# A change to a kernel

A Trainium2 kernel in raw Bass. Each change is traced through the code before it is run; then its result is given, and at the end why.

## The inputs

From the reference program:

~~~python
D_MODEL = 1024
BATCH = 1
SEQ = 512
DEPTH = 2
PLE_DIM = 256
N_A = DEPTH // 2
N_B = DEPTH - N_A
SB_HEAD_DIM = 64
SB_HEADS = D_MODEL // SB_HEAD_DIM
SB_WIDTH = SB_HEADS * SB_HEAD_DIM
DIFF_QK_DIM = 64
DIFF_V_DIM = 2 * DIFF_QK_DIM
DIFF_HEADS = D_MODEL // DIFF_V_DIM
DIFF_QK_WIDTH = DIFF_HEADS * DIFF_QK_DIM
DIFF_WIDTH = DIFF_HEADS * DIFF_V_DIM
N_BUCKETS = 32
MAX_DISTANCE = 128
BLOCK_Q = 128
EPS = 1e-6
NEG_INF = -1e30
kernel_name = "yoco_stickbreak_diffattn_hybrid"
_drawn_inputs = setup_inputs
def setup_inputs(seed: int = 0) -> dict:
    key = jax.random.key(seed)
    ks = jax.random.split(key, 18)
    def nrm(k, shape, scale):
        return jax.random.normal(k, shape, jnp.float32) * scale
    def gain(k, shape):
        return 1.0 + 0.02 * jax.random.normal(k, shape, jnp.float32)
    fan = D_MODEL ** -0.5
    return {
        "x": nrm(ks[0], (BATCH, SEQ, D_MODEL), 1.0),
        "p": nrm(ks[1], (DEPTH, BATCH, SEQ, PLE_DIM), 1.0),
        "attn_norm": gain(ks[2], (DEPTH, D_MODEL)),
        "w_in_a": nrm(ks[3], (N_A, D_MODEL, 4 * SB_WIDTH), fan),
        "w_out_a": nrm(ks[4], (N_A, SB_WIDTH, D_MODEL), SB_WIDTH ** -0.5),
        "kv_norm": gain(ks[5], (D_MODEL,)),
        "w_kv": nrm(ks[6], (D_MODEL, 2 * DIFF_QK_WIDTH + DIFF_WIDTH), fan),
        "w_q_b": nrm(ks[7], (N_B, D_MODEL, 2 * DIFF_QK_WIDTH + DIFF_WIDTH), fan),
        "diff_lambda": nrm(ks[8], (N_B, 4, DIFF_QK_DIM), 0.1),
        "diff_subln": gain(ks[9], (N_B, DIFF_V_DIM)),
        "w_out_b": nrm(ks[10], (N_B, DIFF_WIDTH, D_MODEL), DIFF_WIDTH ** -0.5),
        "rel_bias": nrm(ks[11], (N_BUCKETS, DIFF_HEADS), 0.5),
        "ple_norm": gain(ks[12], (DEPTH, D_MODEL)),
        "w_ple_proj": nrm(ks[13], (DEPTH, PLE_DIM, D_MODEL), PLE_DIM ** -0.5),
        "w_ple_gate": nrm(ks[14], (DEPTH, D_MODEL, D_MODEL), fan),
        "final_norm": gain(ks[15], (D_MODEL,)),
    }
def setup_inputs(seed=0):
    import zlib
    import numpy as np
    out = dict(_drawn_inputs(seed))
    spreads = {}
    factors = {'attn_norm': 3.943,
     'kv_norm': 6.016,
     'diff_subln': 25.184,
     'ple_norm': 41.932,
     'final_norm': 8.164}
    for name, (base, spread) in spreads.items():
        noise = np.random.default_rng([zlib.crc32(name.encode()), seed]).standard_normal(out[name].shape)
        drawn = base * np.exp(spread * noise) if base else spread * noise
        out[name] = __import__('jax').numpy.asarray(drawn.astype(out[name].dtype))
    for name, factor in factors.items():
        out[name] = (out[name] * factor).astype(out[name].dtype)
    return out
~~~

## The kernel

This version passes the check below. Parts that the changes do not touch are left out, as marked.

~~~python
from contextlib import ExitStack
import math
import numpy as np
import concourse.bass as bass
from concourse import mybir
F32 = mybir.dt.float32
F32R = mybir.dt.float32r
ALU = mybir.AluOpType
ACT = mybir.ActivationFunctionType
AX = mybir.AxisListType
D = 1024
S = 512
NT = D // 128
DP = 256
HEADS_A = 16
HEADS_B = 8
NB = 32
# ... lines 18 to 20 left out
UNIT = 1024
U_G, U_V, U_Q, U_O, U_P, U_T, U_LAYER = 0, 8, 16, 32, 40, 44, 52
R_G, R_Q, R_O, R_P, R_T, R_LAYER = 0, 8, 24, 32, 40, 48
UNITS = 2 * U_LAYER
BW = 640
GROUPS = [[(3, 0), (2, 128)], [(1, 0)], [(0, 0)]]
GCOLS = [384, 384, 512]
# ... lines 28 to 34 stand in the diff
        def sb(name, shape, dt=F32, where=ctx):
            return where.enter_context(nc.sbuf_tensor(name, shape, dt))
        def sem(name):
            return ctx.enter_context(nc.semaphore(name))
        bank = [ctx.enter_context(nc.psum_tensor(f"bank{i}", [128, 512], F32)) for i in range(8)]
        h = sb("h", [128, NT * S])
        ph = [sb(f"split{i}_hi", [128, NT * S], F32R) for i in range(2)]
        pl = [sb(f"split{i}_lo", [128, NT * S], F32R) for i in range(2)]
        gp = sb("gp", [128, NT * S])
        wf = sb("w_f32", [128, 2, UNIT])
        wh = sb("w_hi", [128, 4, UNIT], F32R)
        wl = sb("w_lo", [128, 4, UNIT], F32R)
        rms = sb("rms", [128, S])
        rmc = sb("rms_col", [128, 4])
        ssq = sb("ssq", [128, S])
        sq = sb("sq", [128, S])
        tmp = sb("tmp", [128, 2, S])
        ones = sb("ones", [128, 128])
# ... lines 53 to 58 left out
        tb = sb("table_sb", [NB + 1, HEADS_B])
        small = sb("small", [128, 16])
# ... lines 61 to 75 left out
        with tB:
            e1 = sb("e1", [128, 4, S], F32, tB)
            e2 = sb("e2", [128, 2, S], F32, tB)
            bt = sb("bias_tile", [128, 2, S], F32, tB)
            pth = sb("pt_hi", [128, 1280], F32R, tB)
            ptl = sb("pt_lo", [128, 1280], F32R, tB)
# ... lines 82 to 90 stand in the diff
        s_tb = sem("s_tb")
# ... lines 92 to 94 left out
        s_wl = sem("s_wl")
# ... lines 96 to 98 left out
        s_unit = sem("s_unit")
        s_ple = sem("s_ple")
        s_read = sem("s_read")
        s_vres = sem("s_vres")
        s_vh = sem("s_vh")
        s_vl = sem("s_vl")
        s_xh = sem("s_xh")
        s_xl = sem("s_xl")
        s_sq = sem("s_sq")
        s_ss = sem("s_ss")
# ... lines 109 to 123 left out
        s_we = sem("s_we")
# ... lines 125 to 128 left out
        s_og = sem("s_og")
        s_oh = sem("s_oh")
        s_ol = sem("s_ol")
        s_toh = sem("s_toh")
        s_brow = sem("s_brow")
        s_bst = sem("s_bst")
        s_bout = [sem(f"s_bout{i}") for i in range(2)]
        s_t0 = sem("s_t0")
        s_tb0 = sem("s_tb0")
# ... lines 138 to 147 left out
        s_ttr = sem("s_ttr")
# ... lines 149 to 165 left out
        def X(which, k, part=slice(0, S)):
            return which[:, k * S + part.start:k * S + part.stop]
        def tile(buf, k):
            return buf[:, k * S:(k + 1) * S] if isinstance(k, int) else buf[:, bass.ds(k * S, S)]
# ... lines 170 to 178 left out
        def gained(u):
            return u >= U_LAYER and u < U_LAYER + U_O
        block = ctx.enter_context(nc.Block())
        @block.sync
        def _(sp):
# ... lines 184 to 199 left out
            for i in range(2):
                sp.wait_ge(s_bout[i], 16 * (HEADS_B // 2))
        @block.tensor
        def _(pe):
            def mm3(out, lh, ll, rh, rl, start, stop, last=None):
# ... lines 205 to 213 stand in the diff
                if not isinstance(r, int) or r >= 2:
                    pe.wait_ge(s_read, r - 1)
            def unit(u, slot, which, r, ready=None):
                open_unit(u, slot, r)
                for k in range(NT):
                    if ready is not None:
                        pe.wait_ge(ready[0], ready[1] + k + 1)
                    last = product(slot, which, k, k == 0, k == NT - 1)
                last.then_inc(s_unit, 1)
            def stat(v):
                pe.wait_ge(s_ss, 9 * (v + 1))
                pe.matmul(bank[6][:, :], lhsT=ones[:, :], rhs=ssq[:, :], start=True, stop=True)
                for i in range(4):
# ... lines 227 to 247 stand in the diff
                par = (am // 6 + 0) % 2
                if am % 6 == 0:
                    pe.wait_ge(s_qk, P * 2)
                if not isinstance(a, int) or a >= 4:
                    pe.wait_ge(s_we, a - 3)
                qh, ql, kh, kl = aqk
                rows = slice(64 * hd, 64 * hd + 64)
                for n, (i, off) in enumerate(GROUPS[g]):
# ... lines 256 to 258 left out
                    last = mm3(o, kh[rows, par, kc], kl[rows, par, kc], qh[rows, par, qc], ql[rows, par, qc],
# ... lines 260 to 293 left out
            def block_a(P, Pm, dense, attend):
                a0 = P * 6 - 6 if isinstance(P, int) else P * 6 + (-6)
                u0 = P * 2 + U_Q
                for l in range(6):
# ... lines 298 to 303 left out
                    if dense and l < 4:
                        c = l // 2
                        slot = (2 * Pm + c) % 4
                        if l % 2 == 0:
                            open_unit(u0 + c, slot, P * 2 + (R_Q + c))
                        for k in range(4 * (l % 2), 4 * (l % 2) + 4):
                            last = product(slot, 0, k, k == 0, k == NT - 1)
# ... lines 311 to 317 stand in the diff
                with pe.Fori(0, 2) as it:
# ... lines 319 to 338 stand in the diff
                if a % 8 == 0:
                    pe.wait_ge(s_qk, 2 * HEADS_A // 2 + 4 * P)
                rows = slice(64 * (hd % 2), 64 * (hd % 2) + 64)
# ... lines 342 to 367 left out
            def head_b(hd):
                if hd > 0:
                    pe.wait_ge(s_on, hd)
                for j in (2, 3, 1, 0):
# ... lines 372 to 375 left out
                    last = mm3(bank[7][:, 128 * j:S], ph[1][:, v], pl[1][:, v],
                               pth[:, c:c + w], ptl[:, c:c + w], j == 2, True)
                last.then_inc(s_pv, 1)
            def head_stat(hd):
# ... lines 380 to 382 left out
                pe.matmul(bank[6][:, :], lhsT=ones[:, :], rhs=sq[:, :], start=True, stop=True).then_inc(s_nst, 1)
            def block_b(P):
                for l in range(8):
                    a = 8 * P + l - 8
# ... lines 387 to 393 stand in the diff
                            if k == 0:
                                open_unit(U_LAYER + U_Q + 4 * P + c, c, R_LAYER + R_Q + 4 * P + c)
                            last = product(c, 0, k, k == 0, k == NT - 1)
                            if k == NT - 1:
                                last.then_inc(s_unit, 1)
# ... lines 399 to 406 left out
            def gate_project(L):
# ... lines 408 to 444 stand in the diff
            values(0)
# ... lines 446 to 448 left out
            with pe.Fori(1, 4) as it:
                block_a(it * 2, 0, True, True)
# ... lines 451 to 458 stand in the diff
            rest(0)
            gate_project(1)
            values(1)
            pe.wait_ge(s_idn, 2)
# ... lines 463 to 470 stand in the diff
        @block.scalar
        def _(act):
            def split_hi(u, slot, gain):
                if gain:
                    act.wait_ge(s_wg, u + (1 - U_LAYER))
                elif isinstance(u, int):
                    act.wait_ge(s_wd[slot % 2], 16 * (u // 2) + 16)
                act.wait_ge(s_unit, u - 3) if not isinstance(u, int) or u > 3 else None
                act.activation(wh[:, slot, :], wf[:, slot % 2, :], ACT.Copy).then_inc(s_wh, 1)
# ... lines 480 to 508 left out
            def values(L):
                act.wait_ge(s_rms, 4 * L + 2)
                for half in range(2):
                    for j in range(4):
                        c = L * U_LAYER + U_V + j + 2
                        slot = (j + 2) % 4
                        if L == 1:
# ... lines 516 to 521 stand in the diff
                        if i < 3:
# ... lines 523 to 530 stand in the diff
                qh, ql, kh, kl = aqk
                last = isinstance(a, int) and a >= NGA
                if attend and not last:
# ... lines 534 to 578 left out
            def split_heads(L, p, done):
                act.wait_ge(s_unit, L * U_LAYER + U_O)
                act.wait_ge(s_og, done)
                act.activation(X(ph[0], p), tile(gp, p), ACT.Copy).then_inc(s_oh, 1)
            def out_project(L):
                v = 2 * L + 1
                def body(it):
                    for j in range(4):
# ... lines 587 to 604 stand in the diff
                act.wait_ge(s_p, 16 * (L + 1))
                act.activation(psplit[L][0][:, :, :], pstage[L][:, :, :], ACT.Copy).then_inc(s_pfh, 1)
            def embed_gate(L):
                for n in range(4):
                    u = L * U_LAYER + U_P + n
                    split_hi(u + 2, (u + 2) % 4, False)
                norm(2 * L + 1)
                act.preload_act_table(ACT.Sigmoid)
# ... lines 613 to 619 stand in the diff
                    act.wait_ge(s_hg, 8 * L + n + 1)
# ... lines 621 to 626 stand in the diff
                    if 2 <= hd < HEADS_B:
                        act.wait_ge(s_ttr, 8 * (hd - 1))
# ... lines 629 to 698 left out
            for l in range(6):
                slot_a(42 + l, (42 + l) % 12, 8, 0, l, False, True)
# ... lines 701 to 726 stand in the diff
                    slot_b(8 * P + l - 8)
# ... lines 728 to 748 left out
        def _(dve):
            def split_lo(u, slot):
                dve.wait_ge(s_wh, u + 1)
                dve.tensor_tensor(wl[:, slot, :], wf[:, slot % 2, :], wh[:, slot, :], ALU.subtract)\
                   .then_inc(s_wl, 1)
# ... lines 754 to 757 left out
            def stream_lo(v, k, gain):
# ... lines 759 to 762 left out
                else:
                    dve.scalar_tensor_tensor(out, src, gain, hi, ALU.mult, ALU.subtract).then_inc(s_xl, 1)
            def add_squares(v, k):
# ... lines 766 to 799 stand in the diff
                    dve.wait_ge(s_qh, P * 2 + (which + 1))
                    dve.scalar_tensor_tensor(dst[:, Pm, :], tmp[:, which, :], (0.125, 1.0)[which],
                                             hi[:, Pm, :], ALU.mult, ALU.subtract).then_inc(s_qk, 1)
# ... lines 803 to 838 left out
            def split_heads(L, p):
                dve.wait_ge(s_oh, NT * L + p + 1)
                dve.tensor_tensor(X(pl[0], p), tile(gp, p), X(ph[0], p), ALU.subtract).then_inc(s_ol, 1)
            def out_project(L):
                v = 2 * L + 1
                def body(it):
                    for j in range(4):
                        c = L * U_LAYER + U_O + j
                        k = it * 4 + j
# ... lines 848 to 887 stand in the diff
                    dve.wait_ge(s_gm, NT * L + n + 1)
# ... lines 889 to 895 stand in the diff
                dve.reciprocal(small[:, c + 6:c + 8], small[:, c + 4:c + 6]).then_inc(s_rc, 1)
                dve.wait_ge(s_rc, a + 1)
                dve.tensor_scalar(small[:, c + 7:c + 8], small[:, c + 7:c + 8], lam[:, 3:4], None, ALU.mult)\
                   .then_inc(s_nr, 1)
                dve.tensor_scalar(e1[:, a % 4, 0:w], e1[:, a % 4, 0:w], small[:, c + 6:c + 7], None, ALU.mult)\
                   .then_inc(s_e1n, 1)
                dve.wait_ge(s_nr, a + 1)
                dve.wait_ge(s_e1n, a + 1)
                dve.scalar_tensor_tensor(e1[:, a % 4, 0:w], e2[:, a % 2, 0:w], small[:, c + 7:c + 8],
                                         e1[:, a % 4, 0:w], ALU.mult, ALU.add).then_inc(s_pr, 1)
            def slot_b(a):
# ... lines 907 to 910 left out
                if 0 <= a < NSB:
# ... lines 912 to 919 left out
                    for side, buf in enumerate((e1[:, a % 4, 0:w], e2[:, a % 2, 0:w])):
                        dve.wait_ge(s_s, 2 * a + side + 1)
                        dve.tensor_tensor_reduce(buf, bank[2 + side][:, 0:w], bt[:, hd % 2, S - w:S], 1.0, -3e38,
                                                 ALU.add, ALU.max, small[:, c + side:c + side + 1])\
                           .then_inc(s_ttr, 1)
# ... lines 925 to 932 stand in the diff
                        b, c, w = COPIES[n]
# ... lines 934 to 946 stand in the diff
                        dve.scalar_tensor_tensor(bqk[c][1][:, P % 2, :], tmp[:, c % 2, :], (1.0, 0.125)[c // 2],
                                                 bqk[c][0][:, P % 2, :], ALU.mult, ALU.subtract)\
                           .then_inc(s_qk, 1)
            def weights_b(P, l):
                if P < 4 and l in Q_WEIGHTS:
                    u = U_LAYER + U_Q + 4 * P + Q_WEIGHTS.index(l) + 2
                    split_lo(u, u % 4)
            dve.memset(tb[NB:NB + 1, :], NEG).then_inc(s_tb0, 1)
            dve.wait_ge(s_trf, 2)
# ... lines 956 to 963 stand in the diff
            dve.wait_ge(s_lam, 1)
            dve.tensor_reduce(lam[:, 0:2], lpp, AX.X, ALU.add).then_inc(s_lam, 1)
            dve.tensor_scalar(sub[:, :], sub[:, :], 1.0 - LAM_INIT, None, ALU.mult).then_inc(s_lam, 1)
            dve.wait_ge(s_cst, 16)
            split_lo(0, 0)
            dve.wait_ge(s_idn, 2)
# ... lines 970 to 978 stand in the diff
            block_a(1, 1, True, True)
            with dve.Fori(1, 4) as it:
# ... lines 981 to 1026 left out
        def _(pool):
            pool.memset(ones[:, :], 1.0).then_inc(s_trf, 1)
# ... lines 1029 to 1033 left out
            pool.memset(trif[:, :], 0.0).then_inc(s_idn, 1)
# ... lines 1035 to 1040 stand in the diff
                    pool.tensor_copy(dst[:, slot, :, :], view[:, :, bass.ds(n * 128, 128)]).then_inc(s_vp, 1)
            def pair_columns(P, Pm):
# ... lines 1043 to 1049 stand in the diff
                pair_columns(it * 2, 0)
                pair_columns(it * 2 + 1, 1)
            def gain(u, g, per):
                k0 = 0 if per == 128 else 2 * (u % 4)
                t = wf[:, u % 2, :].rearrange("p (k c) -> p k c", c=per)
                n = UNIT // per
                pool.wait_ge(s_wd[u % 2], 16 * (u // 2) + 16)
                col = gn[:, g * NT + k0:g * NT + k0 + n].rearrange("p (k o) -> p k o", o=1).to_broadcast([128, n, per])
                pool.tensor_tensor(t, t, col, ALU.mult).then_inc(s_wg, 1)
            def gate_head(a):
# ... lines 1060 to 1066 stand in the diff
                if n < 4:
                    for m in range(2 * n, 2 * n + 2):
# ... lines 1069 to 1071 left out
                        pool.tensor_scalar(tile(gp, m), tile(gp, m), sub[:, 0:1], None, ALU.mult).then_inc(s_silc, 1)
# ... lines 1073 to 1079 stand in the diff
                    if P < 4 and l in Q_WEIGHTS and q_units:
                        gain(*q_units.pop(0), 128)
                    if a >= 10 and a % 4 == 2:
                        gate_head(a)
# ... lines 1084 to 1089 stand in the diff
    nf = np.maximum(n, 1).astype(np.float32)
    half = NB // 2
    large = half + (np.log(nf / half) / np.float32(math.log(128 / half)) * (NB - half)).astype(np.int32)
    b = np.where(n < half, n, np.minimum(large, NB - 1))
    rows = np.zeros((NB + 1, BW), np.float32)
# ... lines 1095 to 1112 left out
    units = np.concatenate([
        cols(w_in[:, 3 * D:]), slabs(w_in[:, 2 * D:3 * D]),
        woven(cols(w_in[:, :D]), cols(w_in[:, D:2 * D])),
        cols(w_oa), pairs(w_ple_proj[0]), cols(w_ple_gate[0]),
        cols(w_qb[:, D:]), slabs(w_kv[:, D:]),
        woven(cols(w_kv[:, :512]), cols(w_kv[:, 512:D]), cols(w_qb[:, :512]), cols(w_qb[:, 512:D])),
# ... lines 1119 to 1133 left out
    scratch = nc.dram_tensor("bias_rows", (HEADS_B, 128, BW), F32, kind="Internal").ap()
# ... lines 1135 to 1138 left out
~~~

## The check

Each version is built for the chip and then run in the instruction-level simulator with its race detector on. The run must end, and the outputs must be finite and agree with the reference within bounds. A version can fail by a data race, a semaphore race, a deadlock, NaN or inf, wrong values, a read of memory that it has not written, or a refusal by the build. The simulator fills memory that was never written with NaN and refuses most reads of bytes that still belong to an earlier tile.

## Change 1, to the kernel above

~~~diff
--- before.py
+++ after.py
@@ -28,7 +28,11 @@
 NGA = 3 * HEADS_A
 NSB = 4 * HEADS_B
 Q_TILES = [0, 5, 10, 16, 21, 26, 30, 32, 32]
-Q_READ, Q_HI, Q_LO, Q_WEIGHTS = (2, 3, 5, 6.5), (2.5, 3.5, 5.5, 7), (3, 4, 6, 7.5), (0, 2, 3, 5)
+Q_READ, Q_HI, Q_LO, Q_WEIGHTS = (2, 3, 5, 6.25), (2.5, 3.5, 5.5, 6.5), (3, 4, 6, 7), (0, 2, 3, 5)
+G_BANKS = [2, 3, 4, 5]
+V_BANKS = [[6, 7, 0, 1], [2, 3, 6, 7]]
+O_BANKS = [0, 1, 2, 3]
+P_BANKS = [6, 7, 0, 1]
 COPIES = [(6, 1024, 256), (5, 512, 512), (4, 0, 512)]
 def build(nc, xT, pT, w_units, gains, subln, lamp, table, onehot, scratch, outT):
     with ExitStack() as ctx:
@@ -82,9 +86,10 @@
             bqk = [[sb(f"b_{n}{q}", [128, 2, S], F32R, tB) for q in "hl"] for n in ("k1", "k2", "q1", "q2")]
         pstage = [asp, e2]
         psplit = [(aqk[0], aqk[1]), (bqk[0][0], bqk[0][1])]
-        oh = gp[0:NB + 1, 0:BW]
-        toh = gp[0:NB + 1, 1024:1024 + BW]
-        brow = [gp[:, 2048:2048 + BW], gp[:, 3072:3072 + BW]]
+        e1_flat, e2_flat = e1[:, :, :].rearrange("p a n -> p (a n)"), e2[:, :, :].rearrange("p a n -> p (a n)")
+        oh = e1_flat[0:NB + 1, 0:BW]
+        toh = e1_flat[0:NB + 1, BW:2 * BW]
+        brow = [e1_flat[:, 2 * BW:3 * BW], e2_flat[:, 0:BW]]
         s_x = [sem(f"s_x{i}") for i in range(4)]
         s_cst = sem("s_cst")
         s_lp = sem("s_lp")
@@ -205,9 +210,9 @@
                 pe.matmul(out, lhsT=lh, rhs=rh, start=start, stop=False, skip_group_check=True)
                 pe.matmul(out, lhsT=lh, rhs=rl, start=False, stop=False, skip_group_check=True)
                 return pe.matmul(out, lhsT=ll, rhs=rh, start=False, stop=stop, skip_group_check=True)
-            def product(slot, which, k, start, stop):
+            def product(slot, which, k, start, stop, b=None):
                 c = slice(128 * k, 128 * k + 128)
-                return mm3(bank[slot % 2][:, :], wh[:, slot, c], wl[:, slot, c],
+                return mm3(bank[slot % 2 if b is None else b][:, :], wh[:, slot, c], wl[:, slot, c],
                            X(ph[which], k), X(pl[which], k), start, stop)
             def open_unit(u, slot, r):
                 pe.wait_ge(s_wl, u + 1)
@@ -227,21 +232,37 @@
                     last = pe.matmul(bank[7][:, i:i + 1], lhsT=ssq[:, 128 * i:128 * i + 128],
                                      rhs=ones[:, 0:1], start=(i == 0), stop=True, skip_group_check=True)
                 last.then_inc(s_stat, 1)
+            def bias_row(hd):
+                pe.wait_ge(s_toh, hd + 1)
+                if hd == 0:
+                    pe.wait_ge(s_read, R_LAYER + R_G + NT)
+                else:
+                    pe.wait_ge(s_bst, 2 * hd)
+                pe.matmul(bank[4][:, :], lhsT=ones[0:NB + 1, :], rhs=toh[:, 0:512], start=True, stop=True)
+                pe.matmul(bank[5][:, 0:BW - 512], lhsT=ones[0:NB + 1, :], rhs=toh[:, 512:BW],
+                          start=True, stop=True).then_inc(s_brow, 1)
             def values(L):
-                with pe.Fori(0, 2) as half:
-                    pe.wait_ge(s_vl, half * 4 + (8 * L + 1))
+                for half in range(2):
+                    if half == 1:
+                        pe.wait_ge(s_read, L * R_LAYER + R_G + NT)
                     for j in range(4):
-                        pe.wait_ge(s_wl, half * 4 + (L * U_LAYER + U_V + j + 1))
+                        u = L * U_LAYER + U_V + 4 * half + j
+                        pe.wait_ge(s_wl, u + 1)
                         for i in range(4):
+                            if half == 1 and j == 0 and i >= 2:
+                                pe.wait_ge(s_vl, 8 * L + i - 1)
                             rows = slice(128 * i, 128 * i + 128)
                             for kk in range(2):
                                 k = 2 * j + kk
                                 c = slice(512 * kk, 512 * kk + 512)
-                                last = mm3(bank[2 + i][:, :], X(ph[0], k, rows), X(pl[0], k, rows),
+                                last = mm3(bank[V_BANKS[half][i]][:, :], X(ph[0], k, rows), X(pl[0], k, rows),
                                            wh[:, j, c], wl[:, j, c], k == 0, k == NT - 1)
                             if j == 3 and i < 3:
                                 last.then_inc(s_vres, 1)
                         last.then_inc(s_unit, 1)
+                        if L == 1:
+                            bias_row(4 * half + j)
+                pe.wait_ge(s_vl, 8 * L + 4)
             def scores_a(a, am, P):
                 g, hd = am % 3, (am // 3) % 2
                 z = bank[2 + am % 4]
@@ -311,7 +332,7 @@
                         if l % 2:
                             last.then_inc(s_unit, 1)
                     if not dense and l > 0:
-                        out_early(0, l - 1)
+                        out_early(0, l - 1, (0, 1))
                     if attend and not (isinstance(a, int) and a < 3):
                         heads_a(a - 3, (am - 3) % 12, P if l >= 3 else P - 1)
             def tiles(L, U, R, which, ready):
@@ -319,20 +340,18 @@
                     for j in range(4):
                         unit(it * 4 + (L * U_LAYER + U + j), j, which, it * 4 + (L * R_LAYER + R + j),
                              ready if j == 0 else None)
-            def out_early(L, k):
-                for c in range(2):
+            def out_early(L, k, units):
+                for c in units:
                     if k == 0:
-                        open_unit(L * U_LAYER + U_O + c, c, L * R_LAYER + R_O + c)
+                        pe.wait_ge(s_wl, L * U_LAYER + U_O + c + 1)
+                        if c < 2:
+                            pe.wait_ge(s_read, L * R_LAYER + R_O + c - 1)
+                        elif L == 0:
+                            pe.wait_ge(s_we, NGA - 2)
+                        else:
+                            pe.wait_ge(s_ttr, 2 * NSB)
                     pe.wait_ge(s_ol, NT * L + k + 1)
-                    product(c, 0, k, k == 0, False)
-            def bias_row(hd):
-                b = 2 + 2 * (hd % 2)
-                pe.wait_ge(s_toh, hd + 1)
-                if hd >= 2:
-                    pe.wait_ge(s_bst, 2 * hd - 2)
-                pe.matmul(bank[b][:, :], lhsT=ones[0:NB + 1, :], rhs=toh[:, 0:512], start=True, stop=True)
-                pe.matmul(bank[b + 1][:, 0:BW - 512], lhsT=ones[0:NB + 1, :], rhs=toh[:, 512:BW],
-                          start=True, stop=True).then_inc(s_brow, 1)
+                    product(c, 0, k, k == 0, False, O_BANKS[c])
             def scores_b(a, P):
                 i = 3 - a % 4
                 hd = a // 4
@@ -387,7 +406,7 @@
                     if 0 <= a < NSB:
                         scores_b(a, P)
                     if P == 4 and 1 <= l < 6:
-                        out_early(1, l - 1)
+                        out_early(1, l - 1, (0, 1))
                     if P < 4:
                         for m in range(Q_TILES[l], Q_TILES[l + 1]):
                             c, k = m // 8, m % 8
@@ -408,37 +427,47 @@
                 v = 2 * L
                 for k, c in [(0, 0), (1, 0), (0, 1), (1, 1)] + [(k, c) for k in range(2, NT) for c in range(2)]:
                     if k == 0:
-                        open_unit(L * U_LAYER + U_G + c, c, L * R_LAYER + R_G + c)
+                        pe.wait_ge(s_wl, L * U_LAYER + U_G + c + 1)
                     pe.wait_ge(s_xl, 8 * v + k + 1)
-                    last = product(c, 0, k, k == 0, k == NT - 1)
+                    last = product(c, 0, k, k == 0, k == NT - 1, G_BANKS[c])
                     if k == NT - 1:
                         last.then_inc(s_unit, 1)
                 stat(v)
                 for n in range(2, NT):
-                    unit(L * U_LAYER + U_G + n, n % 4, 0, L * R_LAYER + R_G + n)
+                    pe.wait_ge(s_wl, L * U_LAYER + U_G + n + 1)
+                    if n >= 4:
+                        pe.wait_ge(s_read, L * R_LAYER + R_G + n - 3)
+                    for k in range(NT):
+                        last = product(n % 4, 0, k, k == 0, k == NT - 1, G_BANKS[n % 4])
+                    last.then_inc(s_unit, 1)
             def rest(L):
                 base = L * U_LAYER
-                for n in range(NT):
-                    if n < 2:
-                        for k in range(6, NT):
-                            pe.wait_ge(s_ol, NT * L + k + 1)
-                            last = product(n, 0, k, False, k == NT - 1)
-                        last.then_inc(s_unit, 1)
-                    else:
-                        unit(base + U_O + n, n % 4, 0, L * R_LAYER + R_O + n)
-                    if L == 0:
-                        bias_row(n)
+                for k in (6, 7):
+                    for n in range(4):
+                        pe.wait_ge(s_ol, NT * L + k + 1)
+                        last = product(n, 0, k, False, k == NT - 1, O_BANKS[n])
+                        if k == NT - 1:
+                            last.then_inc(s_unit, 1)
+                for n in range(4, NT):
+                    pe.wait_ge(s_wl, base + U_O + n + 1)
+                    pe.wait_ge(s_read, L * R_LAYER + R_O + n - 3)
+                    for k in range(NT):
+                        last = product(n % 4, 0, k, k == 0, k == NT - 1, O_BANKS[n % 4])
+                    last.then_inc(s_unit, 1)
                 pe.wait_ge(s_pfl, L + 1)
                 fh, fl = psplit[L]
                 for n in range(4):
                     pe.wait_ge(s_wl, base + U_P + n + 1)
                     for nn in range(2):
-                        pe.wait_ge(s_read, L * R_LAYER + R_P + 2 * n + nn - 1)
+                        r = 2 * n + nn
+                        if r >= 2:
+                            pe.wait_ge(s_read, L * R_LAYER + R_P + r - (5 if r < 4 else 3))
                         for kk in range(2):
                             c = slice(128 * (2 * nn + kk), 128 * (2 * nn + kk) + 128)
-                            last = mm3(bank[nn][:, :], wh[:, n, c], wl[:, n, c], fh[:, kk, :], fl[:, kk, :],
+                            last = mm3(bank[P_BANKS[r % 4]][:, :], wh[:, n, c], wl[:, n, c], fh[:, kk, :], fl[:, kk, :],
                                        kk == 0, kk == 1)
                         last.then_inc(s_ple if nn == 0 else s_unit, 1)
+                pe.wait_ge(s_read, L * R_LAYER + R_P + 6)
                 stat(2 * L + 1)
                 tiles(L, U_T, R_T, 1, (s_xl, 8 * (2 * L + 1)))
             gate_project(0)
@@ -451,8 +480,10 @@
                 block_a(it * 2 + 1, 1, True, True)
             block_a(8, 0, False, True)
             for a in range(NGA, NGA + 3):
+                for k in range(2 * (a - NGA), 2 * (a - NGA) + 2):
+                    out_early(0, k, (2, 3))
                 if a == NGA + 1:
-                    out_early(0, 5)
+                    out_early(0, 5, (0, 1))
                 if a < NGA + 2:
                     logsums(a - 2, (a - 2) % 12)
                 heads_a(a - 3, (a - 3) % 12, 8)
@@ -463,8 +494,10 @@
             for P in range(5):
                 block_b(P)
             for a in range(NSB, NSB + 5):
+                for k in ((0, 1), (), (2, 3), (4,), (5,))[a - NSB]:
+                    out_early(1, k, (2, 3))
                 if a == NSB + 1:
-                    out_early(1, 5)
+                    out_early(1, 5, (0, 1))
                 tail_b(a)
             rest(1)
             stat(4)
@@ -516,6 +549,12 @@
                             act.wait_ge(s_wg, half * 4 + (c + 1 - U_LAYER))
                             act.wait_ge(s_unit, half * 4 + (c - 3))
                             act.activation(wh[:, slot, :], wf[:, slot % 2, :], ACT.Copy).then_inc(s_wh, 1)
+                            hd = 4 * half + j
+                            if hd > 0:
+                                act.wait_ge(s_brow, hd)
+                            act.activation(toh, oh, ACT.Copy, scale=tb[:, hd:hd + 1]).then_inc(s_toh, 1)
+                            if hd > 0:
+                                bias_out(hd - 1)
                         else:
                             split_hi_loop(half, c, 4, slot)
                     for i in range(4):
@@ -523,8 +562,14 @@
                             act.wait_ge(s_vres, half * 3 + (6 * L + i + 1))
                         else:
                             act.wait_ge(s_unit, half * 4 + (L * U_LAYER + U_V + 4))
-                        act.activation(ph[1][:, 1024 * i + 512 * half:1024 * i + 512 * half + 512], bank[2 + i][:, :], ACT.Copy,
+                        act.activation(ph[1][:, 1024 * i + 512 * half:1024 * i + 512 * half + 512],
+                                       bank[V_BANKS[half][i]][:, :], ACT.Copy,
                                        scale=rmc[:, i:i + 1]).then_inc(s_vh, 1)
+                if L == 1:
+                    bias_out(HEADS_B - 1)
+            def bias_out(hd):
+                act.wait_ge(s_bst, 2 * hd + 2)
+                act.dma_start(scratch[hd], brow[hd % 2]).then_inc(s_bout[hd % 2], 16)
             def stream_hi(v, k, scale):
                 act.activation(tile(ph[v % 2], k), tile(h, k), ACT.Copy, scale=scale).then_inc(s_xh, 1)
             def slot_a(a, am, P, Pm, l, dense, attend):
@@ -587,18 +632,11 @@
                         k = it * 4 + j
                         if k >= 2:
                             split_hi(L * U_LAYER + U_O + k + 2, (k + 2) % 4, False)
-                        if L == 0:
-                            if k > 0:
-                                act.wait_ge(s_brow, k)
-                            act.activation(toh, oh, ACT.Copy, scale=tb[:, k:k + 1]).then_inc(s_toh, 1)
                         act.wait_ge(s_read, it * 4 + (L * R_LAYER + R_O + j + 1))
                         stream_hi(v, k, gcol(3 + L, k))
                         square(v, k, tile(h, k))
                         if k == 5:
                             embed(L)
-                        if L == 0:
-                            act.wait_ge(s_bst, 2 * k + 2)
-                            act.dma_start(scratch[k], brow[k % 2]).then_inc(s_bout[k % 2], 16)
                 for it in range(2):
                     body(it)
             def embed(L):
@@ -613,7 +651,7 @@
                 v = 2 * L + 2
                 for n in range(NT):
                     u = L * U_LAYER + U_T + n
-                    if u + 2 < UNITS:
+                    if u + 2 < UNITS and n < NT - 1:
                         split_hi(u + 2, (u + 2) % 4, gained(u + 2))
                     act.wait_ge(s_read, L * R_LAYER + R_T + n + 1)
                     act.activation(tmp[:, n % 2, :], tmp[:, n % 2, :], ACT.Sigmoid).then_inc(s_sig, 1)
@@ -621,6 +659,8 @@
                     if L == 0:
                         stream_hi(v, n, 1.0)
                     square(v, n, tile(h, n))
+                    if n == NT - 2 and u + 3 < UNITS:
+                        split_hi(u + 3, (u + 3) % 4, gained(u + 3))
             def slot_b(a):
                 if a % 4 == 0 and 0 <= a < NSB:
                     hd = a // 4 + 1
@@ -701,26 +741,25 @@
                 split_heads(0, l, 2 * l + 3)
                 if l in (2, 4):
                     split_hi(U_O + 1 + l // 2, 1 + l // 2, False)
-            act.wait_ge(s_ol, 2)
-            act.dma_start(oh, onehot).then_inc(s_tb, 16)
-            act.wait_ge(s_tb0, 1)
-            act.dma_start(tb[0:NB, :], table).then_inc(s_tb, 16)
             for a in range(NGA, NGA + 2):
                 slot_a(a, a % 12, 9, 1, 0, False, True)
             split_heads(0, 6, 15)
             split_heads(0, 7, 17)
             act.wait_ge(s_ol, NT)
             act.dma_start(pstage[0][:, :, :], pT[0].rearrange("k p t -> p k t")).then_inc(s_p, 16)
-            act.wait_ge(s_tb, 32)
+            act.dma_start(oh, onehot).then_inc(s_tb, 16)
+            act.wait_ge(s_tb0, 1)
+            act.dma_start(tb[0:NB, :], table).then_inc(s_tb, 16)
             out_project(0)
             embed_gate(0)
             gate_project(1)
             act.preload_act_table_set("natural_log_exp_and_others")
+            act.wait_ge(s_tb, 32)
+            values(1)
             for i in range(2):
                 act.wait_ge(s_bout[i], 16 * (HEADS_B // 2))
             load_bias(0)
             load_bias(1)
-            values(1)
             for P in range(5):
                 for l in range(8):
                     dense_b(P, l)
@@ -766,34 +805,43 @@
                 dve.wait_ge(s_sq, k + (8 * v + 1))
                 dve.wait_ge(s_ss, k + (9 * v + 1))
                 dve.tensor_tensor(ssq[:, :], ssq[:, :], sq[:, :], ALU.add).then_inc(s_ss, 1)
-            def scaled(u, r, slot, t):
+            def scaled(u, b, t):
                 dve.wait_ge(s_unit, u + 1)
-                dve.tensor_tensor(tmp[:, t, :], bank[slot % 2][:, :], rms[:, :], ALU.mult).then_inc(s_read, 1)
+                dve.tensor_tensor(tmp[:, t, :], bank[b][:, :], rms[:, :], ALU.mult).then_inc(s_read, 1)
             def gate_project(L):
                 for n in range(NT):
-                    u, r = L * U_LAYER + U_G + n, L * R_LAYER + R_G + n
+                    u = L * U_LAYER + U_G + n
                     split_lo(u + 2, (u + 2) % 4)
                     if n == 0:
                         dve.wait_ge(s_rms, 4 * L + 2)
                     if n >= 2:
                         dve.wait_ge(s_silu, NT * L + n - 1)
-                    scaled(u, r, n, n % 2)
+                    scaled(u, G_BANKS[n % 4], n % 2)
             def values(L):
                 dve.wait_ge(s_silu, NT * (L + 1))
-                with dve.Fori(0, 2) as half:
+                for half in range(2):
                     for j in range(4):
-                        c = L * U_LAYER + U_V + j + 2
-                        split_lo(half * 4 + c, (j + 2) % 4)
+                        split_lo(L * U_LAYER + U_V + 4 * half + j + 2, (j + 2) % 4)
+                        if L == 1 and 4 * half + j > 0:
+                            bias_row(4 * half + j - 1)
                     for i in range(4):
-                        dst = bass.ds(half * 512 + 1024 * i, 512)
-                        dve.wait_ge(s_vh, half * 4 + (8 * L + i + 1))
-                        dve.scalar_tensor_tensor(pl[1][:, dst], bank[2 + i][:, :], rmc[:, i:i + 1],
+                        dst = slice(UNIT * i + 512 * half, UNIT * i + 512 * half + 512)
+                        dve.wait_ge(s_vh, 8 * L + 4 * half + i + 1)
+                        dve.scalar_tensor_tensor(pl[1][:, dst], bank[V_BANKS[half][i]][:, :], rmc[:, i:i + 1],
                                                  ph[1][:, dst], ALU.mult, ALU.subtract).then_inc(s_vl, 1)
+                if L == 1:
+                    bias_row(HEADS_B - 1)
+            def bias_row(hd):
+                dve.wait_ge(s_brow, hd + 1)
+                if hd >= 2:
+                    dve.wait_ge(s_bout[hd % 2], 16 * (hd // 2))
+                dve.tensor_copy(brow[hd % 2][:, 0:512], bank[4][:, :]).then_inc(s_bst, 1)
+                dve.tensor_copy(brow[hd % 2][:, 512:BW], bank[5][:, 0:BW - 512]).then_inc(s_bst, 1)
             def slot_a(a, am, P, Pm, l, dense, attend):
                 qh, ql, kh, kl = aqk
                 if dense and l in (2, 4):
                     which = l // 2 - 1
-                    scaled(P * 2 + (U_Q + which), None, which, which)
+                    scaled(P * 2 + (U_Q + which), which, which)
                 if dense and l in (3, 5):
                     which = (l - 3) // 2
                     dst, hi = (ql, kl)[which], (qh, kh)[which]
@@ -848,40 +896,32 @@
                         if k >= 2:
                             split_lo(it * 4 + (c + 2), (j + 2) % 4)
                         dve.wait_ge(s_unit, it * 4 + (c + 1))
-                        dve.tensor_tensor(tile(h, k), tile(h, k), bank[j % 2][:, :], ALU.add).then_inc(s_read, 1)
+                        dve.tensor_tensor(tile(h, k), tile(h, k), bank[O_BANKS[j]][:, :],
+                                          ALU.add).then_inc(s_read, 1)
                         stream_lo(v, k, gcol(3 + L, k))
-                        add_squares(v, k)
+                        if k == NT - 1:
+                            add_squares(v, k)
                         if k == 6:
                             dve.wait_ge(s_pfh, L + 1)
                             dve.tensor_tensor(psplit[L][1][:, :, :], pstage[L][:, :, :], psplit[L][0][:, :, :],
                                               ALU.subtract).then_inc(s_pfl, 1)
-                        if L == 0:
-                            b = 2 + 2 * (k % 2)
-                            dve.wait_ge(s_brow, k + 1)
-                            if k >= 2:
-                                dve.wait_ge(s_bout[k % 2], 16 * (k // 2))
-                            dve.tensor_copy(brow[k % 2][:, 0:512], bank[b][:, :]).then_inc(s_bst, 1)
-                            dve.tensor_copy(brow[k % 2][:, 512:BW], bank[b + 1][:, 0:BW - 512]).then_inc(s_bst, 1)
                 for it in range(2):
                     body(it)
             def embed_gate(L):
-                if L == 0:
-                    for i in range(2):
-                        dve.wait_ge(s_bout[i], 16 * (HEADS_B // 2))
                 for n in range(4):
                     u = L * U_LAYER + U_P + n
                     split_lo(u + 2, (u + 2) % 4)
                     for nn in range(2):
                         dve.wait_ge(s_ple if nn == 0 else s_unit, 4 * L + n + 1 if nn == 0 else u + 1)
-                        dve.tensor_copy(tile(gp, 2 * n + nn), bank[nn][:, :]).then_inc(s_read, 1)
+                        dve.tensor_copy(tile(gp, 2 * n + nn), bank[P_BANKS[(2 * n + nn) % 4]][:, :]).then_inc(s_read, 1)
                 v = 2 * L + 2
                 clear(v)
                 dve.wait_ge(s_rms, 2 * (2 * L + 2))
                 for n in range(NT):
                     u = L * U_LAYER + U_T + n
-                    if u + 2 < UNITS:
+                    if u + 2 < UNITS and n < NT - 1:
                         split_lo(u + 2, (u + 2) % 4)
-                    scaled(u, None, n, n % 2)
+                    scaled(u, n % 2, n % 2)
                     t = tmp[:, n % 2, :]
                     dve.wait_ge(s_sig, NT * L + n + 1)
                     dve.tensor_tensor(t, t, tile(gp, n), ALU.mult).then_inc(s_gm, 1)
@@ -889,7 +929,10 @@
                     dve.tensor_tensor(tile(h, n), tile(h, n), t, ALU.add).then_inc(s_hg, 1)
                     if L == 0:
                         stream_lo(v, n, None)
-                    add_squares(v, n)
+                    if n == NT - 1:
+                        add_squares(v, n)
+                    if n == NT - 2 and u + 3 < UNITS:
+                        split_lo(u + 3, (u + 3) % 4)
             def combine(a):
                 w, c = S - 128 * (a % 4), 8 * (a % 2)
                 dve.wait_ge(s_e, 2 * a + 2)
@@ -925,8 +968,7 @@
                     dve.wait_ge(s_ttr, 2 * a + 2)
                     dve.tensor_scalar(small[:, c + 2:c + 4], small[:, c:c + 2], -1.0, None, ALU.mult)\
                        .then_inc(s_nm, 1)
-                if 1 <= a < NSB + 1:
-                    combine(a - 1)
+                results_b(a // 8 + 1, a % 8 + 0.25)
                 for n in range(3):
                     hd, r = divmod(a - 4 - n, 4)
                     if r == 0 and 0 <= hd < HEADS_B:
@@ -934,13 +976,15 @@
                         dve.wait_ge(s_pth, 3 * hd + n + 1)
                         dve.tensor_tensor(ptl[:, c:c + w], bank[b][:, 0:w], pth[:, c:c + w], ALU.subtract)\
                            .then_inc(s_pte, 1)
+                if 1 <= a < NSB + 1:
+                    combine(a - 1)
             def results_b(P, l):
                 if P < 4:
                     if l in Q_READ:
                         c = Q_READ.index(l)
                         if 4 * P + c >= 2:
                             dve.wait_ge(s_qk, 2 * (HEADS_A // 2) + 4 * P + c - 1)
-                        scaled(U_LAYER + U_Q + 4 * P + c, None, c, c % 2)
+                        scaled(U_LAYER + U_Q + 4 * P + c, c % 2, c % 2)
                     if l in Q_LO:
                         c = Q_LO.index(l)
                         dve.wait_ge(s_qh, 2 * (HEADS_A // 2) + 4 * P + c + 1)
@@ -956,8 +1000,7 @@
             dve.tensor_scalar(neg1[:, :], ones[:, :], -1.0, None, ALU.mult).then_inc(s_one, 1)
             dve.tensor_copy(tri[:, :], trif[:, :]).then_inc(s_one, 1)
             dve.tensor_scalar(future[:, :], trif[:, :], -NEG, None, ALU.mult).then_inc(s_one, 1)
-            dve.memset(small[:, 0:8], 0.0).then_inc(s_vl, 1)
-            dve.memset(small[:, 8:16], 0.0).then_inc(s_og, 1)
+            dve.memset(small[:, :], 0.0).then_inc(s_og, 1)
             clear(0)
             dve.wait_ge(s_lp, 32)
             dve.tensor_tensor(lpp, lp[:, 0:4:2, :], lp[:, 1:4:2, :], ALU.mult).then_inc(s_lam, 1)
@@ -970,9 +1013,9 @@
             dve.tensor_copy(idr[:, :], trif[:, :]).then_inc(s_one, 1)
             for k in range(NT):
                 stream_lo(0, k, gcol(0, k))
-                add_squares(0, k)
                 if k == 1:
                     split_lo(1, 1)
+            add_squares(0, NT - 1)
             gate_project(0)
             values(0)
             block_a(0, 0, True, False)
@@ -1035,6 +1078,12 @@
             pool.wait_ge(s_idn, 1)
             pool.affine_select(out=trif[:, :], in_=trif[:, :], compare_op=ALU.not_equal, fill=1.0, base=0,
                                pattern=[[-1, 128]], channel_multiplier=1).then_inc(s_idn, 1)
+            def add_squares(v, k):
+                pool.wait_ge(s_sq, 8 * v + k + 1)
+                pool.wait_ge(s_ss, 9 * v + k + 1)
+                pool.tensor_tensor(ssq[:, :], ssq[:, :], sq[:, :], ALU.add).then_inc(s_ss, 1)
+            for k in range(NT - 1):
+                add_squares(0, k)
             def value_columns(n, slot):
                 for src, dst in ((ph[1], vph), (pl[1], vpl)):
                     view = src[:, :].rearrange("p (i c) -> p i c", i=4)
@@ -1043,7 +1092,7 @@
                 if not (isinstance(P, int) and P < 2):
                     pool.wait_ge(s_av, P * 6 - 6)
                 value_columns(P, Pm)
-            pool.wait_ge(s_vl, 9)
+            pool.wait_ge(s_vl, 8)
             pair_columns(0, 0)
             pair_columns(1, 1)
             with pool.Fori(1, 4) as it:
@@ -1060,7 +1109,12 @@
                 hd = (a - 10) // 4
                 pool.wait_ge(s_on, hd + 1)
                 pool.tensor_tensor(tile(gp, hd), ssq[:, :], tile(gp, hd), ALU.mult).then_inc(s_og, 1)
-            for n in range(U_V):
+            for v in (1, 2):
+                for k in range(NT - 1):
+                    if v == 2 and k >= 5:
+                        gain(U_LAYER + U_G + k - 5, 2, 128)
+                    add_squares(v, k)
+            for n in range(2, U_V):
                 gain(U_LAYER + U_G + n, 2, 128)
             for n in range(U_Q - U_V):
                 gain(U_LAYER + U_V + n, 1, 512)
@@ -1073,7 +1127,7 @@
             q_units = [(U_LAYER + U_Q + n, 1 if n % 4 < 2 else 2) for n in range(16)]
             for n in range(2):
                 gain(*q_units.pop(0), 128)
-            pool.wait_ge(s_vl, 17)
+            pool.wait_ge(s_vl, 16)
             for P in range(5):
                 for l in range(8):
                     a = 8 * P + l - 8
@@ -1084,6 +1138,9 @@
             for a in range(NSB, NSB + 7):
                 if a % 4 == 2:
                     gate_head(a)
+            for v in (3, 4):
+                for k in range(NT - 1):
+                    add_squares(v, k)
 def bucket_rows():
     dist = 511 - np.arange(BW)
     n = np.maximum(dist, 0)
~~~

### Trace

1. Hunks in order.
 - Constants: `Q_READ` index 3 becomes 6.25, `Q_HI` 6.5, `Q_LO` 7. New tables `G_BANKS`, `V_BANKS`, `O_BANKS`, `P_BANKS`.
 - `oh`, `toh`, `brow` leave `gp` for `e1` and `e2`.
 - PE: `product` takes a bank; `bias_row` moves to banks 4/5 inside `values(1)`; `values` is unrolled; `out_early` covers units 2 and 3 in banks 2 and 3; `gate_project` and `rest` use four banks.
 - ACT: `toh` and `bias_out` sit in `values(1)`; `oh` and `tb` are loaded after `s_ol` 8; the split of unit u+3 moves to the end of n=6.
 - DVE: matching banks, `bias_row`, only the k=7 square add, `combine` after the copies, the `s_vl` memset merged into `s_og`.
 - Pool: square adds k=0..6, gains 52 and 53 interleaved, `s_vl` waits 8 and 16.

2. `s_vl` base. The removed memset gave one count. Pool 9→8 and 17→16 match eight increments per layer. In PE half 1, bank 6 (i=2) waits 8L+1 and bank 7 (i=3) waits 8L+2, which are the half 0 reads of `V_BANKS[0][0]` and `[1]`. The memset of `small` still raises `s_og` once, so `split_heads(0,l,2*l+3)` keeps its base. No other printed wait uses the old base.

3. Value banks. Half 0 writes 6, 7, 0, 1. Could it overwrite `stat` in 6/7 before it is read? Unit 8 needs `s_wl` 9, made by `split_lo(u+2)` at n=6, after DVE's `wait_ge(s_rms, 4 * L + 2)`. That same count guards the use of `rmc`, so both statistics have been produced. For L=1, banks 0/1 were last read by `scaled` in `embed_gate(0)`. PE waits for 48+0+1=49 at gate n=4, above all 48 layer-0 reads. Half 1 banks 2/3 wait `R_G + NT`. After the loop, `s_vl` 8L+4 frees 0/1 for the q units. Banks 2, 3, 6 and 7 of half 1 are freed by the later `s_qk`, which DVE raises after its last `s_vl`.

4. Gate banks. n=4 reuses bank 2 and waits R_G+1, the read of n=0; n=7 waits R_G+4, the read of n=3. For L=1, banks 2/3 held O units 6/7 (reads 31 and 32). The later `R_P + 6` wait in `rest(0)` covers them.

5. O and P banks. O n=4 waits 25, the read of unit 0; n=7 waits 28. P r=2 goes to bank 0 and waits 29, the read of O unit 4; r=3 waits 30 for unit 5. r=4 (bank 6) waits R_P+1, r=5 +2, r=6 +3, r=7 +4, each the read four trips back. `stat` writes 6/7 after R_P+6, so r=4 and r=5 are read. T unit 0 (bank 0) waits 39, which includes r=6; unit 1 waits 40.

6. Early output. Layer 0 units 2/3 wait `s_we` 46, meaning a=0..45. z banks: a=44 uses 2, a=45 uses 3, a=46 uses 4, a=47 uses 5. Logsums 45 was issued at PE step 47, so 46 can be reached. k runs 0,1 / 2,3 / 4,5 at a=48, 49, 50, and `rest` adds 6,7: each k once. Layer 1 waits `s_ttr` 64, all score reads, and covers 0,1,2,3,4,5. Each group has its own bank, so no start flag clears another group, as the Trainium skill's PSUM page demands. Does a weight arrive too late? For L=0, ACT splits 34 and 35 at l=2 and 4. For L=1 the splits of U_O+2 and U_O+3 are among omitted lines, so that point is not established here.

7. Bias handshake in `values(1)`, hd=0: ACT writes `toh`, PE finishes unit 0, waits `s_toh` 1 and `s_read` 56, raises `s_brow` 1. hd=1: ACT waits `s_brow` 1, writes `toh`; DVE splits, then copies row 0 (`s_bst` 2); PE waits `s_bst` 2; ACT sends row 0. hd=3 at the half boundary: PE waits `s_toh` 4 and `s_bst` 6. ACT trip 3 needs `s_brow` 3 and DVE trip 3 copies row 2, both upstream. PE then starts half 1, and its i=2 wait needs DVE's reads, which follow `bias_row(2)`. No cycle. hd=7: ACT needs `s_brow` 7; DVE ends with row 7, needing `s_bout[1]` 48, three sends (1, 3, 5), the last issued at trip 6. The final `s_bst` 16 lets row 7 go; both `s_bout` reach 64.

8. Bytes of the new rows. `oh` is 0..2559 of `e1`, `toh` 2560..5119, `brow[0]` 5120..7679, within 8192; `brow[1]` fits `e2`. The operands are F32 on 33 or 128 partitions, legal for PE, DVE and DMA. Is `oh` over `asp` or `aqk`, live during the PLE step? The first allocations of the A scope are in omitted lines, so overlap cannot be excluded. `toh` and `brow` come after those products, since ACT waits for layer 1's `s_unit`. First `e1` use in `slot_b` needs a bias tile, loaded after all `s_bout`.

9. Square adds. Per v: clear, seven Pool adds, one DVE add, total 9. Pool k waits 9v+k+1, DVE k=7 waits 9v+8, PE waits 9v+9. Increments from two engines form one chain, so no wait can be met by another increment. The Pool waits also satisfy the GPSIMD page's rule on consecutive Pool instructions.

10. Can the interleaved gains block? At T n=6 ACT splits unit 52, needing gain 52, which Pool does after add 4. Gain 53 precedes add 6 and needs wf slot 1, released by unit 51 at n=5. ACT splits 53 after square 6, before square 7, which needs add 6. Free. In layer 1, u+3=105 exceeds 104, so nothing is skipped or repeated.

11. Layer B timing. Unit c=3 ends in PE step 6 (`Q_TILES` 30..32). DVE reads at 6.25 through `results_b(a // 8 + 1, a % 8 + 0.25)`; a=-2 gives P=0, l=6.25. ACT's 6.5 follows and DVE's 7 after it. The tmp slot waits `s_qk` for c=1. Do the copies before `combine(a-1)` depend on it? For n=0, 1, 2 at a=4hd+4, +5, +6, the `head_b` order with widths 256, 384+128 and 512 suggests rows no later than a-3; the transposes themselves are not printed.

12. Weighing: every printed bank reuse, count and handshake closes. The riskiest new access is `oh` in `e1` while `asp` and `aqk` are live; what places those is unprinted, while its later reuse is closed by the `s_bout` waits before `load_bias`. The second open point is layer 1's early units 2/3. The forecast is a pass.

Verdict before the run: it passes the check (chance of passing: 75 in 100).

### Result

The version passed the check.

## Why change 1 passed

A near version deadlocked:

~~~text
DeadlockException: Deadlock detected!
simulate(): machine quiescent with 10 timeline(s) still parked — deadlock:
  Core 0: PE waits for DVE, DVE waits for PE.
  The program has branches, so an instruction said to be still to come may never run.
  Core 0: PE is stuck at I-1431 (EventSemaphore, just before kernel.py:209): s_wl (Sem111) is 36 and must be >= 37. DVE I-5520 (TensorTensor, kernel.py:790) would add 1, but comes 2 instructions after I-5517, where DVE is stuck; 67 more instructions would add to it.
[cut]
~~~

From that version to this one (the hunks that bear on the fault; 6 others are left out):

~~~diff
--- before.py
+++ after.py
@@ -232,4 +233,13 @@
                                      rhs=ones[:, 0:1], start=(i == 0), stop=True, skip_group_check=True)
                 last.then_inc(s_stat, 1)
+            def bias_row(hd):
+                pe.wait_ge(s_toh, hd + 1)
+                if hd == 0:
+                    pe.wait_ge(s_read, R_LAYER + R_G + NT)
+                else:
+                    pe.wait_ge(s_bst, 2 * hd)
+                pe.matmul(bank[4][:, :], lhsT=ones[0:NB + 1, :], rhs=toh[:, 0:512], start=True, stop=True)
+                pe.matmul(bank[5][:, 0:BW - 512], lhsT=ones[0:NB + 1, :], rhs=toh[:, 512:BW],
+                          start=True, stop=True).then_inc(s_brow, 1)
             def values(L):
                 for half in range(2):
@@ -251,4 +261,6 @@
                                 last.then_inc(s_vres, 1)
                         last.then_inc(s_unit, 1)
+                        if L == 1:
+                            bias_row(4 * half + j)
                 pe.wait_ge(s_vl, 8 * L + 4)
             def scores_a(a, am, P):
@@ -341,12 +353,4 @@
                     pe.wait_ge(s_ol, NT * L + k + 1)
                     product(c, 0, k, k == 0, False, O_BANKS[c])
-            def bias_row(hd):
-                b = 4 + 2 * (hd % 2)
-                pe.wait_ge(s_toh, hd + 1)
-                if hd >= 2:
-                    pe.wait_ge(s_bst, 2 * hd - 2)
-                pe.matmul(bank[b][:, :], lhsT=ones[0:NB + 1, :], rhs=toh[:, 0:512], start=True, stop=True)
-                pe.matmul(bank[b + 1][:, 0:BW - 512], lhsT=ones[0:NB + 1, :], rhs=toh[:, 512:BW],
-                          start=True, stop=True).then_inc(s_brow, 1)
             def scores_b(a, P):
                 i = 3 - a % 4
@@ -446,6 +450,4 @@
                             last.then_inc(s_unit, 1)
                 for n in range(4, NT):
-                    if L == 0:
-                        bias_row(n - 4)
                     pe.wait_ge(s_wl, base + U_O + n + 1)
                     pe.wait_ge(s_read, L * R_LAYER + R_O + n - 3)
@@ -453,6 +455,4 @@
                         last = product(n % 4, 0, k, k == 0, k == NT - 1, O_BANKS[n % 4])
                     last.then_inc(s_unit, 1)
-                    if L == 0:
-                        bias_row(n)
                 pe.wait_ge(s_pfl, L + 1)
                 fh, fl = psplit[L]
@@ -552,4 +550,10 @@
                             act.wait_ge(s_unit, half * 4 + (c - 3))
                             act.activation(wh[:, slot, :], wf[:, slot % 2, :], ACT.Copy).then_inc(s_wh, 1)
+                            hd = 4 * half + j
+                            if hd > 0:
+                                act.wait_ge(s_brow, hd)
+                            act.activation(toh, oh, ACT.Copy, scale=tb[:, hd:hd + 1]).then_inc(s_toh, 1)
+                            if hd > 0:
+                                bias_out(hd - 1)
                         else:
                             split_hi_loop(half, c, 4, slot)
@@ -624,8 +633,4 @@
                         if k >= 2:
                             split_hi(L * U_LAYER + U_O + k + 2, (k + 2) % 4, False)
-                        if L == 0:
-                            if k > 0:
-                                act.wait_ge(s_brow, k)
-                            act.activation(toh, oh, ACT.Copy, scale=tb[:, k:k + 1]).then_inc(s_toh, 1)
                         act.wait_ge(s_read, it * 4 + (L * R_LAYER + R_O + j + 1))
                         stream_hi(v, k, gcol(3 + L, k))
@@ -822,4 +823,6 @@
                     for j in range(4):
                         split_lo(L * U_LAYER + U_V + 4 * half + j + 2, (j + 2) % 4)
+                        if L == 1 and 4 * half + j > 0:
+                            bias_row(4 * half + j - 1)
                     for i in range(4):
                         dst = slice(UNIT * i + 512 * half, UNIT * i + 512 * half + 512)
@@ -827,4 +830,12 @@
                         dve.scalar_tensor_tensor(pl[1][:, dst], bank[V_BANKS[half][i]][:, :], rmc[:, i:i + 1],
                                                  ph[1][:, dst], ALU.mult, ALU.subtract).then_inc(s_vl, 1)
+                if L == 1:
+                    bias_row(HEADS_B - 1)
+            def bias_row(hd):
+                dve.wait_ge(s_brow, hd + 1)
+                if hd >= 2:
+                    dve.wait_ge(s_bout[hd % 2], 16 * (hd // 2))
+                dve.tensor_copy(brow[hd % 2][:, 0:512], bank[4][:, :]).then_inc(s_bst, 1)
+                dve.tensor_copy(brow[hd % 2][:, 512:BW], bank[5][:, 0:BW - 512]).then_inc(s_bst, 1)
             def slot_a(a, am, P, Pm, l, dense, attend):
                 qh, ql, kh, kl = aqk
@@ -895,20 +906,8 @@
                             dve.tensor_tensor(psplit[L][1][:, :, :], pstage[L][:, :, :], psplit[L][0][:, :, :],
                                               ALU.subtract).then_inc(s_pfl, 1)
-                        if L == 0:
-                            b = 4 + 2 * (k % 2)
-                            dve.wait_ge(s_brow, k + 1)
-                            if k >= 2:
-                                dve.wait_ge(s_bout[k % 2], 16 * (k // 2))
-                            dve.tensor_copy(brow[k % 2][:, 0:512], bank[b][:, :]).then_inc(s_bst, 1)
-                            dve.tensor_copy(brow[k % 2][:, 512:BW], bank[b + 1][:, 0:BW - 512]).then_inc(s_bst, 1)
                 for it in range(2):
                     body(it)
             def embed_gate(L):
-                if L == 0:
-                    dve.wait_ge(s_brow, HEADS_B)
                 for n in range(4):
-                    if L == 0 and n == 2:
-                        for i in range(2):
-                            dve.wait_ge(s_bout[i], 16 * (HEADS_B // 2))
                     u = L * U_LAYER + U_P + n
                     split_lo(u + 2, (u + 2) % 4)
~~~

The easiest place to break is the three-engine exchange that builds the bias rows. DVE makes the low weight halves, and it also drains the row that PE must first produce.

In the near version, `rest(0)` at n=4 runs `bias_row(0)`, then waits for `s_wl` 37. DVE's `out_project` at k=1 waits `dve.wait_ge(s_brow, k + 1)`, which is 2. It splits unit 36, the increment to 37, only at k=2. PE's second bias row comes after unit 36's product. Each waits for the other, and the message shows `s_wl` at 36 with the adding TensorTensor I-5520 behind DVE's stop at I-5517. The message does not name the semaphore DVE waits on; `s_brow` is likely.

This version moves the rows to `values(1)`. DVE trip hd runs `split_lo(L * U_LAYER + U_V + 4 * half + j + 2, (j + 2) % 4)` and only then `bias_row(4 * half + j - 1)`. For hd=1 it splits unit 63, then takes row 0. PE issued row 0 right after unit 60, whose low half came three splits earlier, at n=6 of `gate_project(1)`. PE's next wait for a drained row, `s_bst` 2, falls after unit 61, which is already split. When DVE waits for a row, the splits are therefore already issued three units past the unit that the row follows (two for row 7). The rule, that no wait may depend on an increment behind it, comes from the code and the message.

On a chip. No chip run of this version is shown, and a pass in the simulator leaves that open.

The trace in hindsight. The forecast was right. Step 7 decided it: it followed `s_toh`, `s_brow`, `s_bst` and `s_bout` through hd=0, 1, 3 and 7 and found no cycle. Those counts recompute, 56, 2, 6, 48, 16 and 64 among them. It said "DVE splits, then copies row 0" only for hd=1, and did not name the splits already issued past the unit that the row follows as the reason that the weights cannot block.



Steps 6, 8 and 11 rested partly on left-out lines: the layer 1 weight splits, the placement of `asp` and `aqk` against `e1`, and the transposes. The pass settles these for the simulator: no deadlock, race or wrong value came from them. Step 12 ranked `oh` in `e1` as riskiest, while the near run's deadlock points to the row handshake.

To carry over. When a side task with its own produce-and-drain handshake is woven into a weight pipeline, write out both engines' order for the first trips and check that the draining engine issues the split PE needs next before it waits for a row that PE issues after that unit.
